# A change to a kernel

A Trainium2 kernel in Tile. Each change is traced through the code before it is run; then its result is given, and at the end why.

## The inputs

From the reference program:

~~~python
D_MODEL = 1024
BATCH = 1
SEQ = 256
DEPTH = 2
N_A_LAYERS = (DEPTH + 1) // 2
N_C_LAYERS = DEPTH // 2
D_FF = 4 * D_MODEL
EPS = 1e-6
NEG = -1e30
CONV_WIDTH = D_MODEL // 2
CONV_GROUPS = 8
CONV_K = 3
MLA_HEADS = 8
MLA_NOPE = 64
MLA_ROPE = 32
MLA_V = 64
MLA_KV_RANK = 256
MLA_Q_RANK = 3 * MLA_KV_RANK
ROPE_THETA = 10000.0
MLA_Q_BLOCK = 128
A_IN = 3 * CONV_WIDTH + MLA_Q_RANK + MLA_KV_RANK + MLA_ROPE
A_MIX = CONV_WIDTH + MLA_HEADS * MLA_V
NSA_HEADS = 16
NSA_GROUPS = 4
NSA_REP = NSA_HEADS // NSA_GROUPS
NSA_DH = 64
CMP_LEN = 32
CMP_STRIDE = 16
SLC_LEN = 64
N_SEL = 16
WINDOW = 512
NSA_Q_BLOCK = 32
FORCE_BONUS = 1e4
KV_W = NSA_GROUPS * NSA_DH
C_MIX = NSA_HEADS * NSA_DH
C_IN = C_MIX + 6 * KV_W + 3 * NSA_HEADS
CHUNK = 64
N_META = 16
PAD_FRONT = 128 - N_META
Q_BLOCK = 128
NORM_EPS = 1e-6
NEG_INF = -1e30
A_HEADS = 8
A_DIM = 64
IDX_HEADS = 8
IDX_DIM = 64
IDX_SCALE = (IDX_DIM ** -0.5) * (IDX_HEADS ** -0.5)
TOPK_MAX = 256
B_HEADS = 4
B_DK = 64
B_DV = 128
def setup_inputs(seed=0):
    out = dict(first_inputs(seed))
    for name, value in second_inputs(seed + 1).items():
        if name != "x":
            out[name + "_2"] = value
    return out
def setup_inputs(seed=0):
    import zlib
    import numpy as np
    out = dict(_drawn_inputs(seed))
    spreads = {}
    factors = {'a_q_norm': 6.515,
     'a_kv_norm': 4.178,
     'c_cmp_pe_k': 8.0,
     'rel_bias_2': 8.0,
     'norm_g_2': 3.895,
     'final_g_2': 2.878,
     'gla_gate_b_2': 5.421}
    for name, (base, spread) in spreads.items():
        noise = np.random.default_rng([zlib.crc32(name.encode()), seed]).standard_normal(out[name].shape)
        drawn = base * np.exp(spread * noise) if base else spread * noise
        out[name] = __import__('jax').numpy.asarray(drawn.astype(out[name].dtype))
    for name, factor in factors.items():
        out[name] = (out[name] * factor).astype(out[name].dtype)
    return out
~~~

## The kernel

This version passes the check below. Parts that the changes do not touch are left out, as marked.

~~~python
import math
from contextlib import ExitStack, nullcontext
import numpy as np
import concourse.bacc as _bacc
import concourse.bass as bass
import concourse.tile as _tile
from concourse import mybir
F32 = mybir.dt.float32
F32R = mybir.dt.float32r
AF = mybir.ActivationFunctionType
OP = mybir.AluOpType
AX = mybir.AxisListType
PSUM = bass.MemoryType.PSUM
D = 1024
SEQ = 256
META = 16
T2 = SEQ + META
# ... lines 18 to 24 left out
def _tiles(w, per=2):
# ... lines 26 to 68 left out
    for p, hs in enumerate(_nsa_heads()):
# ... lines 70 to 139 left out
def _prep_2(o, meta, rel_bias, norm_g, final_g, w_ab, w2, gb, w_out_ab, w_cd, w_out_cd):
# ... lines 141 to 152 left out
    cq, ck, cv, cg, dq, dk, dv, dg = np.split(w_cd, np.cumsum([256, 256, 512, 512, 512, 512, 512]).tolist(), 1)
# ... lines 154 to 202 left out
        self.tiles, self.w = tiles, tiles[0].shape[1]
# ... lines 204 to 215 left out
        self.ready, self.after = [], []
# ... lines 217 to 220 left out
        one = self.extra is not None and self.count % (RAWS + 1) == RAWS
# ... lines 222 to 248 left out
HALVES = slice(0, 64), slice(64, 128)
class K:
# ... lines 251 to 259 left out
        self.held = {}
        self.pools = {"d": pool("pd", 2, space=PSUM), "m": pool("pm", 2, space=PSUM), "w": pool("pw", 4, space=PSUM)}
    def psum(self, which):
        return self.pools[which].tile([128, 512], F32, tag="p" + which, name="p" + which)
    def mm(self, out, lhsT, rhs, start=True, stop=True):
        self.pe = self.nc.tensor.matmul(out, lhsT, rhs, start=start, stop=stop, skip_group_check=True).ins
# ... lines 266 to 274 left out
        self.nc.vector.tensor_tensor(lo, src, hi.bitcast(F32), op=OP.subtract)
    def start(self):
# ... lines 277 to 281 left out
        src = i["xT"].rearrange("p (k n) -> p k n", k=8)
# ... lines 283 to 291 left out
        self.ident, self.mean = cg[:, :128], cg[:, 128:129]
# ... lines 293 to 300 left out
    def row(self, n, tag="r", **k):
        return self.np_.tile([128, T2], F32, tag=tag, name=tag, **k)[:, :n]
    def pair(self, n, tag, **k):
        t = self.np_.tile([128, 2 * T2], F32, tag=tag, name=tag, **{"bufs": 3, **k})
        return t[:, :2 * n].rearrange("p (k n) -> p k n", k=2)
    def power(self, ms, scale, eps=None):
        nc = self.nc
        p, n = ms.shape
        r = self.np_.tile([128, 8], F32, tag="rc", name="rc", bufs=6)[:p, :n]
        if eps is None:
            self.first = nc.vector.tensor_scalar(r, ms, scale, EPS, op0=OP.mult, op1=OP.add).ins
        else:
            self.first = nc.vector.tensor_tensor(r, ms, eps, op=OP.add).ins
        nc.gpsimd.tensor_tensor(r, r, self.mhalf[:p, :n], op=OP.pow)
        return r
# ... lines 316 to 324 left out
        ps = self.psum("m")
# ... lines 326 to 345 left out
        self.sqs, self.tiles = [], (T_SEQ if n == SEQ else T_ALL, None)
# ... lines 347 to 354 left out
    def lead(self, two, third, hx, lx, n, outer=True):
        tiles, meta = self.tiles
        off = n - tiles[-1][1]
        ps = self.psum("m")
        sums = ps[:, 508:508 + len(tiles)]
# ... lines 360 to 377 left out
    def done(self, i, n, acc):
# ... lines 379 to 389 left out
        add = lambda e, a, b: e.tensor_tensor(self.sqs[a], self.sqs[a], self.sqs[b], op=OP.add)
# ... lines 391 to 399 left out
    def cross(self, x, g2, xh, xl, meta=None, eps=None):
        nc, xn = self.nc, self.xn
        ps = self.sums
# ... lines 403 to 408 left out
        self.st.after = [self.first, self.last]
# ... lines 410 to 413 left out
        row = ps[:, :SEQ]
        self.sqs, self.tiles = [], (T_SEQ, meta)
# ... lines 416 to 421 left out
        add = lambda k: after(nc.vector.tensor_tensor, xn[:, k], xn[:, k], x[:, k], op=OP.add)
# ... lines 423 to 435 left out
        self.st.after = [prev, last]
# ... lines 437 to 455 left out
        ps = self.psum("m")[:META, :1]
# ... lines 457 to 474 left out
    def proj(self, outs, ws, xh, xl, kt=8, hook=None, outer=False, order=None):
        tiles = [(m, o, st, *w) for ot, w in zip(outs, ws) for m, (o, st) in enumerate(ot)]
# ... lines 477 to 484 left out
    def take2(self, n, xh, xl, kt=8):
        ws = [self.st.take() for _ in range(n)]
        zs = [self.psum("d").rearrange("p (t n) -> p t n", t=2) for _ in range(n)]
# ... lines 488 to 490 left out
    def tiles2(self, n, xh, xl, s=slice(0, T2), banks="dd"):
        ws = [self.st.take() for _ in range(n)]
        ps = [[self.psum(b)[:, :s.stop - s.start] for b in banks[2 * i:2 * i + 2]] for i in range(n)]
        self.proj([[(p, True) for p in pp] for pp in ps], ws, lambda k: xh[:, k, s], lambda k: xl[:, k, s])
        return [p for pp in ps for p in pp]
    def mlp(self, xh, xl, before=None):
        nc = self.nc
        with self.tc.tile_pool(name="mlp", bufs=2) as mp:
            hs, res = {}, None
# ... lines 500 to 509 left out
            zs = [self.psum(b).rearrange("p (t n) -> p t n", t=2) for b in "ddww"]
            outs = [[(z[:, 0], True), (z[:, 1], False)] for z in zs]
            ws = [self.st.take(), self.st.take()]
# ... lines 513 to 533 left out
        ps = self.psum("m")[:, 508:510]
# ... lines 535 to 537 left out
        nc.vector.tensor_scalar(q, ps, EPS, None, op0=OP.add)
        nc.vector.scalar_tensor_tensor(self.eps, q, EPS, q, op0=OP.mult, op1=OP.mult)
    def lead2(self, xh, xl, outer=True):
        zs = [self.psum(b).rearrange("p (t n) -> p t n", t=2) for b in "ddww"]
        outs = [[(z[:, 0], True), (z[:, 1], False)] for z in zs]
        ws = [self.st.take(), self.st.take()]
# ... lines 544 to 562 left out
    def layer_a(self, xh, xl):
# ... lines 564 to 566 left out
        with tc.tile_pool(name="la", bufs=1) as lp, tc.tile_pool(name="la2", bufs=2) as l2, \
                tc.tile_pool(name="la3", bufs=3) as l3:
# ... lines 569 to 583 left out
            zs, r = self.lead2(xh, xl, outer=False)
# ... lines 585 to 617 left out
            held = {}
# ... lines 619 to 704 left out
    def mla_scores(self, p, qt, kt, mask, l3, bank):
        nc = self.nc
        sms = []
        for h in (2 * p, 2 * p + 1):
# ... lines 709 to 712 left out
            st = l3.tile([128, 4], F32, tag="st", name="st")
            for q, (a, b) in enumerate(((0, 128), (128, 384))):
                nc.vector.tensor_tensor_reduce(sm[:, a:b], s[:, a:b], mask[:, a:b], scale=1.0, scalar=3e38,
                                               op0=OP.add, op1=OP.min, accum_out=st[:, q:q + 1])
                nc.scalar.activation(sm[:, a:b], sm[:, a:b], AF.Exp, scale=-1.0, bias=st[:, q:q + 1],
                                     accum_out=st[:, 2 + q:3 + q])
# ... lines 719 to 748 left out
    def layer_c(self, xh, xl):
        nc, tc = self.nc, self.tc
        with tc.tile_pool(name="lc", bufs=1) as lp, tc.tile_pool(name="lc2", bufs=2) as l2:
# ... lines 752 to 764 left out
            zs, r = self.lead2(xh, xl)
# ... lines 766 to 866 left out
    def nsa_compress(self, ps, blk, w1, cw, half, kbd, vbd, lp):
# ... lines 868 to 894 left out
        nc.vector.tensor_copy(
            hr[64:128], hg[64:128].rearrange("p gp gg n -> p gp (gg n)")[:, :, None, :].broadcast_to([64, 2, 4, 32]))
# ... lines 897 to 901 left out
    def nsa_cmp(self, ps, gp, qt, kbd, cs, gt, pct, l2):
# ... lines 903 to 908 left out
        sm = l2.tile([128, 16, 16], F32, tag="scm", name="scm", bufs=1)
        sf = sm.rearrange("p a b -> p (a b)")
        st = l2.tile([128, 2, 16], F32, tag="st1", name="st1")
        nc.vector.tensor_tensor(sf, s, cs[:, 256 * gp:256 * gp + 256], op=OP.add)
        nc.vector.tensor_reduce(st[:, 0], sm, axis=AX.X, op=OP.min)
        nc.vector.tensor_tensor(sm, sm, st[:, 0, :, None].broadcast_to([128, 16, 16]), op=OP.subtract)
        nc.scalar.activation(sf, sf, AF.Exp, scale=-1.0)
        nc.vector.tensor_reduce(st[:, 1], sm, axis=AX.X, op=OP.add)
# ... lines 917 to 919 left out
        nc.vector.tensor_tensor(sm, sm, st[:, 1, :, None].broadcast_to([128, 16, 16]), op=OP.mult)
        s = ps[:, :256]
        for j in range(2):
            nc.tensor.transpose(s[:, 128 * j:128 * j + 128], sf[:, 128 * j:128 * j + 128], self.ident)
        nc.vector.tensor_copy(pct[:, gp].rearrange("p b c -> p (b c)"), s)
    def nsa_scores(self, p, q2, kh, kl, gt, l2, bank):
# ... lines 926 to 930 left out
        for gg in range(2):
            st = l2.tile([128, 2, 2, 2], F32, tag=f"st{gg}", name=f"st{gg}")
            h = HALVES[gg]
            pm = []
            for t in range(2):
# ... lines 936 to 940 left out
                pt = l2.tile([128, 2, t + 1, 128], F32, tag=f"pm{t}", name=f"pm{t}", bufs=3)
                pm.append(pt)
                bias = (cb[:, gg, 0:128] if t == 0 else cb[:, gg, 128:384]).rearrange("p (kt n) -> p kt n", n=128)
                for b in range(2):
                    o = pt[:, b]
                    nc.vector.tensor_tensor_reduce(o, s[:, b], bias, scale=1.0, scalar=3e38, op0=OP.add, op1=OP.min,
                                                   accum_out=st[:, 0, t, b:b + 1])
                    nc.scalar.activation(o, o, AF.Exp, scale=-1.0, bias=st[:, 0, t, b:b + 1],
                                         accum_out=st[:, 1, t, b:b + 1])
# ... lines 950 to 952 left out
            for t in range(2):
                for b in range(2):
                    if t and b:
                        nc.scalar.activation(pm[t][:, b], pm[t][:, b], AF.Copy, scale=f[:, t, b:b + 1])
                    else:
                        nc.vector.tensor_scalar(pm[t][:, b], pm[t][:, b], f[:, t, b:b + 1], None, op0=OP.mult)
            for b in range(2):
                tp = self.psum("m")
                for j, src in enumerate((pm[0][:, b, 0], pm[1][:, b, 0], pm[1][:, b, 1])):
                    nc.tensor.transpose(tp[:, 128 * j:128 * j + 128], src, self.ident)
# ... lines 963 to 965 left out
                else:
                    nc.scalar.activation(d, tp[:, :384], AF.Copy)
                pts[gg, b] = d
        return pts
    def nsa_out(self, p, pts, vt, vbd, pct, mh, ml):
        gp, r = p // 4, p % 4
        o = self.psum("m")[:, :SEQ]
        q = slice(32 * r, 32 * r + 32)
        self.mm(o, vbd[q, gp].rearrange("p g d -> p (g d)"), pct[q, gp].rearrange("p t n -> p (t n)"), True, False)
        for b in range(2):
            for kt in range(2):
                for gg in range(2):
                    c = 256 * b + 64 * (2 * gp + gg)
                    qs = slice(0, 256) if kt == 0 else slice(128, 256)
                    src = pts[gg, b][:, 0:256] if kt == 0 else pts[gg, b][:, 256:384]
                    self.mm(o[64 * gg:64 * gg + 64, qs], vt[:, kt, c:c + 64], src, False, b == 1 and kt == 1)
        self.hilo(mh[:, p], ml[:, p], o)
    def by_token(self, dst, tiles):
        nc = self.nc
        n = len(tiles)
        for t, (a, b) in enumerate(((0, 16), (16, 144), (144, 272))):
            ps = self.psum("m")
            for j, x in enumerate(tiles):
                nc.tensor.transpose(ps[:b - a, 128 * j:128 * j + 128], x[:, a:b], self.ident)
            if t == 1:
                nc.vector.tensor_copy(dst[:b - a, t], ps[:b - a, :128 * n])
            else:
                nc.scalar.activation(dst[:b - a, t], ps[:b - a, :128 * n], AF.Copy)
    def values(self, xh, xl, r, pool, l2, name):
        v = pool.tile([128, 3, 512], F32, tag="tok", name=name)
        tmp = []
        for b in range(2):
            for j, p in enumerate(self.tiles2(1, xh, xl)):
                f = l2.tile([128, T2], F32, tag=f"vf{j}", name=f"vf{j}")
                self.nc.vector.tensor_tensor(f, p, r, op=OP.mult)
                tmp.append(f)
        self.by_token(v, tmp)
        return v
    def rel_table(self, hot, rb):
        nc = self.nc
        ps = self.psum("w")[0:8, :400]
        self.mm(ps, rb[0:32], hot[0:32])
        v = self.np_.tile([8, 400], F32, tag="rv", name="rv", bufs=1)
# ... lines 1009 to 1012 left out
        nc.sync.dma_start(d2, d1.rearrange("h c -> (h c)")[None, :].broadcast_to([128, 3200]))
# ... lines 1014 to 1017 left out
    def layer_ab(self, xh, xl, x, g):
        nc, tc = self.nc, self.tc
        with tc.tile_pool(name="ab", bufs=1) as lp, tc.tile_pool(name="ab2", bufs=2) as l2:
# ... lines 1021 to 1025 left out
            mix = self.xt(T2, "mix")
            mk = [tile([128, wd], f"sc{t}") for t, wd in ((0, 144), (1, 272))]
            w = [self.st.take() for _ in range(2)]
# ... lines 1029 to 1032 left out
            def rest(hook):
                self.proj([[(ps[2], True), (ps[3], True)]], [self.st.take()], hx, lx, hook=hook)
                pq.extend(self.psum(b)[:, :T2] for b in "wm")
                self.proj([[(p, True) for p in pq]], [self.st.take()], hx, lx)
            _, r = self.lead(([[(zn, True)], [(ps[0], True), (ps[1], True)]], w), rest, hx, lx, T2)
# ... lines 1038 to 1048 left out
            for j, p in enumerate(pq):
# ... lines 1050 to 1052 left out
            for j, p in enumerate(self.tiles2(1, xh, xl)):
# ... lines 1054 to 1058 left out
                kd.append(kdj)
            self.by_token(kdt, kd)
            for dst, rr in ((ak, r), (aq, rq)):
                for b in range(2):
                    for j, p in enumerate(self.tiles2(1, xh, xl)):
                        nc.vector.tensor_tensor(dst[:, 2 * b + j], p, rr, op=OP.mult)
            avt = self.values(xh, xl, r, l2, l2, "avt")
            def silu(dst):
                for j, p in enumerate(self.tiles2(1, xh, xl)):
                    z = l2.tile([128, T2], F32, tag="sz", name="sz")
                    nc.vector.tensor_tensor(z, p, rh, op=OP.mult)
                    nc.scalar.activation(dst[:, j], z, AF.Tanh)
                    nc.vector.scalar_tensor_tensor(dst[:, j], dst[:, j], 1.0, z, op0=OP.add, op1=OP.mult)
            mh, ml = self.xg("xh", F32R, T2), self.xg("xl", F32R, T2)
            silu(mix[:, 0:2])
            with tc.tile_pool(name="dsa", bufs=2) as dp:
# ... lines 1075 to 1078 left out
                def attn(p):
                    self.dsa_out(p, *pts.pop(p), avt, vb, smt, mix, dp)
                    parts.append(p)
                def gla(j):
                    self.gla(j, qg, kg, kdt, bvt, dec, cau, mix, dp)
                    parts.extend((4 + 2 * j, 5 + 2 * j))
                parts = []
# ... lines 1086 to 1089 left out
                silu(mix[:, 4:6])
                attn(1)
                scores(2)
                silu(mix[:, 2:4])
                attn(2)
                gla(0)
                ps = [self.psum("w")[:, :T2] for _ in range(4)]
                scores(3, "d")
                silu(mix[:, 6:8])
                gla(1)
                for k in parts:
                    self.hilo(mh[:, k], ml[:, k], mix[:, k])
                attn(3)
                self.hilo(mh[:, 3], ml[:, 3], mix[:, 3])
                self.show("mixh", mh.bitcast(F32))
                hx, lx = lambda k: mh[:, k], lambda k: ml[:, k]
                self.proj([[(ps[0], True), (ps[1], True)], [(ps[2], True), (ps[3], True)]],
                          [self.st.take() for _ in range(2)], hx, lx, outer=True, order=parts)
                yh, yl = self.ag("akq", F32R), self.ag("gs", F32R)
                self.sqs, self.tiles = [], (T_ALL, None)
                for b in range(4):
                    for j, p in enumerate(ps[2 * b:2 * b + 2] if b < 2 else
                                          self.tiles2(1, mh, ml, banks="dd" if b == 2 else "mm")):
                        k = 2 * b + j
                        nc.vector.tensor_tensor(x[:, k], x[:, k], p, op=OP.add)
                        self.split(x[:, k], g[:, k:k + 1], yh[:, k], yl[:, k])
                    self.sqs.append(self.square(x[:, 2 * b:2 * b + 2], T2))
                return yh, yl
    def decays(self, nz, eb, en, ed, gp):
# ... lines 1119 to 1122 left out
        one = tile([128, 1], "one")
        nc.vector.memset(one, 1.0)
        for j in range(2):
            p = self.psum("m")[:, :T2]
            self.mm(p, w2[96:112, 128 * j:128 * j + 128], nz[96:112])
            nc.vector.tensor_scalar(zz[:, j], p, gb[:, j:j + 1], None, op0=OP.add)
# ... lines 1129 to 1131 left out
        nc.vector.scalar_tensor_tensor(la, zz, 0.0, la, op0=OP.min, op1=OP.subtract)
        for j in range(2):
            for a, b in ((0, 16), (16, 80), (80, 144), (144, 208), (208, 272)):
                nc.vector.tensor_tensor_scan(bc[:, j, a:b], one.broadcast_to([128, b - a]), la[:, j, a:b],
                                             initial=0.0, op0=OP.mult, op1=OP.add)
# ... lines 1137 to 1139 left out
        for j in range(2):
            nc.vector.tensor_tensor(ed[:, j, 0:16], bc[:, j, 15:16].broadcast_to([128, 16]), bc[:, j, 0:16],
                                    op=OP.subtract)
            bv4 = bc[:, j, 16:].rearrange("p (c n) -> p c n", n=64)
            nc.vector.tensor_tensor(ed[:, j, 16:].rearrange("p (c n) -> p c n", n=64),
                                    bv4[:, :, 63:64].broadcast_to([128, 4, 64]), bv4, op=OP.subtract)
# ... lines 1146 to 1150 left out
    def select(self, nz, ps, r, mk, iq, gp, l2):
# ... lines 1152 to 1159 left out
        for t in range(2):
            nc.tensor.transpose(p[:, 8 * t:8 * t + 8], nz[64:72, 16 + 128 * t:144 + 128 * t], self.ident[64:72, 64:72])
        nc.vector.tensor_scalar(iw.rearrange("p a b -> p (a b)"), p[:, :16], 64 ** -0.5 * 8 ** -0.5, None,
                                op0=OP.mult)
        for t, sc in enumerate(mk):
            wd = sc.shape[1]
            for h in range(8):
                hs = slice(64 * (h % 2), 64 * (h % 2) + 64)
                p = self.psum("w")[:, :wd]
                self.mm(p, iq[hs, h // 2, 16 + 128 * t:144 + 128 * t], ik[hs, :wd])
# ... lines 1170 to 1173 left out
                else:
                    nc.vector.scalar_tensor_tensor(sc, rl, iw[:, t, h:h + 1], sc, op0=OP.mult, op1=OP.add)
            nc.vector.memset(sc[0:64, wd - 64:wd], -BIG)
            m8 = gp.tile([128, 8], F32, name=f"m8{t}")
            for _ in range(8):
# ... lines 1179 to 1181 left out
    def gla(self, j, qg, kg, kdt, bvt, dec, cau, mix, gp):
        nc = self.nc
        pc = [self.psum("w"), self.psum("w")]
        st = gp.tile([128, 4, 128], F32, tag="gst", name="gst", bufs=1)
        for c in range(4):
# ... lines 1187 to 1192 left out
            src = pc[bank][:, col:col + 128]
            if c == 0:
                nc.vector.tensor_copy(st[:, 0], src)
            else:
                nc.vector.scalar_tensor_tensor(st[:, c], st[:, c - 1], dec[:, j, c:c + 1], src,
                                               op0=OP.mult, op1=OP.add)
        os_, ss, sm = [], gp.tile([128, 4], F32, tag="gss", name="gss"), gp.tile([16, 2], F32, tag="gsm", name="gsm")
        jk = gp.tile([128, 128], F32, tag="gjk", name="gjk")
        for hf in range(2):
            h = 2 * j + hf
            hs = slice(64 * hf, 64 * hf + 64)
            p = self.psum("w")
            for t in range(2):
                ts = slice(16 + 128 * t, 144 + 128 * t)
                self.mm(p[:, 128 * t:128 * t + 128], kg[hs, j, ts], qg[hs, j, ts])
            self.mm(p[0:16, 256:272], kg[hs, j, 0:16], qg[hs, j, 0:16])
            at = gp.tile([128, 272], F32, tag="gat", name="gat")
            nc.vector.tensor_tensor(at[:, 0:256].rearrange("p (t n) -> p t n", t=2),
                                    p[:, 0:256].rearrange("p (t n) -> p t n", t=2),
                                    cau[:, None, :].broadcast_to([128, 2, 128]), op=OP.mult)
            nc.vector.tensor_tensor(at[0:16, 256:272], p[0:16, 256:272], cau[0:16, 0:16], op=OP.mult)
            o = self.psum("w")[:, :384]
            vs = slice(128 * h, 128 * h + 128)
            for t in range(2):
                self.mm(o[:, 128 * t:128 * t + 128], at[:, 128 * t:128 * t + 128], bvt[:, 1 + t, vs], t == 0, False)
            self.mm(o[0:16, 256:384], at[0:16, 256:272], bvt[0:16, 0, vs], False, False)
            for c in range(4):
                self.mm(o[64 * (c % 2):64 * (c % 2) + 64, 128 * (c // 2):128 * (c // 2) + 128],
                        qg[hs, j, 16 + 64 * c:80 + 64 * c], st[hs, c], False, c >= 2)
            ob = gp.tile([128, 384], F32, tag="gob", name="gob")
            nc.vector.tensor_copy(ob[:, 0:256], o[:, 0:256])
            nc.vector.tensor_copy(ob[0:16, 256:384], o[0:16, 256:384])
            for t in range(2):
                nc.scalar.activation(jk, ob[:, 128 * t:128 * t + 128], AF.Square, accum_out=ss[:, 2 * hf + t:2 * hf + t + 1])
            nc.scalar.activation(jk[0:16], ob[0:16, 256:384], AF.Square, accum_out=sm[:, hf:hf + 1])
            os_.append(ob)
        rs, rm = self.power(ss, 1.0 / 128), self.power(sm, 1.0 / 128)
        for hf in range(2):
            h = 2 * j + hf
            dg = gp.tile([128, 272], F32, tag="gdg", name="gdg")
            for t in range(2):
                nc.vector.tensor_scalar(dg[:, 128 * t:128 * t + 128], self.ident, rs[:, 2 * hf + t:2 * hf + t + 1], None,
                                        op0=OP.mult)
            nc.vector.tensor_scalar(dg[0:16, 256:272], self.ident[0:16, 0:16], rm[:, hf:hf + 1], None, op0=OP.mult)
            oT = self.psum("m")[:, :T2]
            for t in range(2):
                ts = slice(128 * t, 128 * t + 128)
                self.mm(oT[:, 16 + 128 * t:144 + 128 * t], os_[hf][:, ts], dg[:, ts], t == 0, False)
            self.mm(oT[:, 0:16], os_[hf][0:16, 256:384], dg[0:16, 256:272], False, True)
            nc.vector.tensor_tensor(mix[:, 4 + h], oT, mix[:, 4 + h], op=OP.mult)
    def dsa_meta(self, aq, ak, avt, skew, rep, half, dp):
# ... lines 1244 to 1246 left out
        vb = dp.tile([32, 4, 2, 64], F32, tag="vb", name="vb", bufs=1)
# ... lines 1248 to 1250 left out
        tm = dp.tile([16, 8, 16], F32, tag="tm", name="tm", bufs=1)
        nc.sync.dma_start(tm, skew[0:16, :, 144:160])
        pm = [self.psum("w"), self.psum("w")]
        sm = dp.tile([16, 8, 16], F32, tag="sm", name="sm", bufs=1)
        s2 = dp.tile([16, 2, 8], F32, tag="s2", name="s2", bufs=1)
        for h in range(8):
            hs = slice(64 * (h % 2), 64 * (h % 2) + 64)
            self.mm(pm[h % 2][0:16, 16 * (h // 2):16 * (h // 2) + 16], aq[hs, h // 2, 0:16], ak[hs, h // 2, 0:16])
        for g in range(2):
            nc.vector.tensor_tensor(sm[:, g::2], pm[g][0:16, 0:64].rearrange("p (a b) -> p a b", b=16),
                                    tm[:, g::2], op=OP.add)
        nc.vector.tensor_reduce(s2[:, 0], sm, axis=AX.X, op=OP.min)
        nc.vector.tensor_tensor(sm, sm, s2[:, 0, :, None].broadcast_to([16, 8, 16]), op=OP.subtract)
        nc.scalar.activation(sm, sm, AF.Exp, scale=-1.0)
        nc.vector.tensor_reduce(s2[:, 1], sm, axis=AX.X, op=OP.add)
        nc.vector.reciprocal(s2[:, 1], s2[:, 1])
        nc.vector.tensor_tensor(sm, sm, s2[:, 1, :, None].broadcast_to([16, 8, 16]), op=OP.mult)
        p = self.psum("m")
        for h in range(8):
            nc.tensor.transpose(p[0:16, 16 * h:16 * h + 16], sm[:, h], self.ident[0:16, 0:16])
        smt = dp.tile([16, 8, 16], F32, tag="smt", name="smt", bufs=1)
        nc.vector.tensor_copy(smt.rearrange("p a b -> p (a b)"), p[0:16, :128])
        return vb, smt
    def dsa_scores(self, pr, aq, ak, skew, mk, dp, bank):
# ... lines 1275 to 1277 left out
        for g in range(2):
            h = 2 * pr + g
            hs = slice(64 * g, 64 * g + 64)
            tt = dp.tile([128, T2], F32, tag="tt", name="tt")
            nc.sync.dma_start(tt, skew[:, h])
            st = dp.tile([128, 4], F32, tag="st", name="st", bufs=4)
            bs = []
            for t, wd in ((0, 144), (1, 272)):
                s = self.psum(bank)[:, :wd]
                self.mm(s, aq[hs, pr, 16 + 128 * t:144 + 128 * t], ak[hs, pr, :wd])
                b = dp.tile([128, wd], F32, tag=f"b{t}", name=f"b{t}")
                bs.append(b)
                nc.gpsimd.tensor_tensor(b, tt[:, T2 - wd:], mk[t], op=OP.add)
                nc.vector.tensor_tensor_reduce(b, s, b, scale=1.0, scalar=3e38, op0=OP.add, op1=OP.min,
                                               accum_out=st[:, t:t + 1])
                nc.scalar.activation(b, b, AF.Exp, scale=-1.0, bias=st[:, t:t + 1], accum_out=st[:, 2 + t:3 + t])
            nc.vector.reciprocal(st[:, 2:4], st[:, 2:4])
            for t, b in enumerate(bs):
# ... lines 1296 to 1299 left out
            for j, src in enumerate((bs[0][:, 16:144], bs[1][:, 16:144], bs[1][:, 144:272])):
                nc.tensor.transpose(p[:, 128 * j:128 * j + 128], src, self.ident)
# ... lines 1302 to 1304 left out
            else:
                nc.scalar.activation(pt, p[:, :384], AF.Copy)
            pts.append(pt)
        p = self.psum("m")
        for t in range(2):
            nc.tensor.transpose(p[0:32, 128 * t:128 * t + 128], pmeta[:, t].rearrange("p a b -> p (a b)"), self.ident)
        pmt = dp.tile([32, 256], F32, tag="pmt", name="pmt")
        nc.scalar.activation(pmt, p[0:32, :256], AF.Copy)
        return pts, pmt
    def dsa_out(self, pr, pts, pmt, avt, vb, smt, mix, dp):
        nc = self.nc
        o = self.psum("m")[:, :T2]
        self.mm(o[:, 16:272], vb[:, pr].rearrange("p a b -> p (a b)"), pmt, True, False)
        cols = [slice(64 * (2 * pr + g), 64 * (2 * pr + g) + 64) for g in range(2)]
# ... lines 1319 to 1322 left out
        for g in range(2):
            self.mm(o[64 * g:64 * g + 64, 0:16], avt[0:16, 0, cols[g]], smt[:, 2 * pr + g], False, True)
        nc.vector.tensor_tensor(mix[:, pr], o, mix[:, pr], op=OP.mult)
# ... lines 1326 to 1330 left out
    def layer_cd(self, xh, xl, x):
        nc, tc = self.nc, self.tc
        BF = mybir.dt.bfloat16
        S = slice(16, T2)
        with tc.tile_pool(name="cd", bufs=1) as lp, tc.tile_pool(name="cd2", bufs=2) as l2, \
                tc.tile_pool(name="cd4", bufs=4) as l4:
            tile = lambda shape, name: lp.tile(shape, F32, name=name)
            ccd = tile([128, 2 * T2 + 3 * 128 + 66], "ccd")
            nc.sync.dma_start(ccd, self.i["ccd"])
            big = self.xg("xl", F32, T2).rearrange("p a b -> p (a b)")
            dect, ck = [big[:, a:b].rearrange("p (k n) -> p k n", n=T2) for a, b in ((0, 4 * T2), (4 * T2, 6 * T2))]
            cq = big[:, 6 * T2:6 * T2 + 2 * SEQ].rearrange("p (k n) -> p k n", n=SEQ)
            nc.sync.dma_start(dect, self.i["cdec"].rearrange("p (h n) -> p h n", h=4))
            cuts = np.cumsum([0, T2, T2, 128, 128, 128, 64, 2]).tolist()
            cos, sin, perm, anti, mask, rep, half = [ccd[:, a:b] for a, b in zip(cuts, cuts[1:])]
# ... lines 1346 to 1354 stand in the diff
            dkr = big[:, :4 * T2].rearrange("p (k n) -> p k n", n=T2)
            dq = big[:, 4 * T2:4 * T2 + 4 * SEQ].rearrange("p (k n) -> p k n", n=SEQ)
            ps = [self.psum(b)[:, :T2] for b in "ddwwww"]
            pdq = [p[:, :SEQ] for p in ps[4:]]
            w = [self.st.take() for _ in range(2)]
            hx, lx = lambda k: xh[:, k], lambda k: xl[:, k]
            _, r = self.lead(([[(ps[0], True), (ps[1], True)], [(ps[2], True), (ps[3], True)]], w),
                             lambda hook: self.proj([[(p, True) for p in pdq]], [self.st.take()],
                                                    lambda k: xh[:, k, S], lambda k: xl[:, k, S], hook=hook),
                             hx, lx, T2)
            rk = tile([128, T2], "rk")
            nc.vector.tensor_scalar(rk, r, 0.125, None, op0=OP.mult)
            dk = []
            for j in range(4):
                f = l2.tile([128, T2], F32, tag=f"vf{j % 2}", name=f"dk{j}")
                nc.vector.tensor_tensor(f, ps[j], r, op=OP.mult)
                dk.append(f)
            dvr = tile([128, 2, 512], "dvr")
            dkt = l2.tile([128, 3, 512], F32, tag="tok", name="dkt")
            self.by_token(dkt, dk)
            for j in range(4):
                p = self.psum("w")[:, :T2]
                c = slice(128 * j, 128 * j + 128)
                nc.tensor.transpose(p[:, 0:128], dkt[:, 2, c], anti)
                nc.tensor.transpose(p[:, 128:256], dkt[:, 1, c], anti)
                nc.tensor.transpose(p[:, 256:272], dkt[0:16, 0, c], anti[0:16, 112:128])
                if j % 2 == 0:
                    nc.vector.tensor_copy(dkr[:, j], p)
                else:
                    nc.scalar.activation(dkr[:, j], p, AF.Copy)
            for b in range(2):
# ... lines 1386 to 1392 stand in the diff
                    nc.vector.tensor_tensor(z, p, r[:, S], op=OP.mult)
                    nc.scalar.activation(dst[:, j], z, AF.Sigmoid)
                    nc.gpsimd.tensor_tensor(dst[:, j], dst[:, j], z, op=OP.mult)
            def rotary(dst, rr, s):
                for j, q in enumerate(self.tiles2(1, xh, xl, s)):
                    n = s.stop - s.start
                    z = l2.tile([128, T2], F32, tag="sz", name="rz")[:, :n]
                    nc.vector.tensor_tensor(z, q, rr[:, s], op=OP.mult)
                    p = self.psum("w")[:, :n]
                    self.mm(p, perm, z)
                    nc.vector.tensor_tensor(dst[:, j], p, sin[:, s], op=OP.mult)
# ... lines 1404 to 1410 stand in the diff
                    p = self.psum("w")
                    for k in range(4):
                        nc.tensor.transpose(p[:, 128 * k:128 * k + 128],
                                            x[:, 4 * hf + k, 16 + 128 * t:144 + 128 * t], self.ident)
                    nc.scalar.activation(xtok[:, t, 512 * hf:512 * hf + 512], p, AF.Copy)
            mix = self.xt(SEQ, "mix2")
            dvt = self.values(xh, xl, r, l2, l2, "dvt")
            for t in range(2):
                p = self.psum("w")
                self.mm(p, anti, dvt[:, 1 + t])
                nc.scalar.activation(dvr[:, t], p, AF.Copy)
            p = self.psum("w")[0:64]
            self.mm(p, rep[0:16], dvt[0:16, 0])
            vb = tile([64, 4, 2, 64], "vb")
# ... lines 1425 to 1496 stand in the diff
            P = 2 * q + pr
            o = self.psum("m")[:, :SEQ]
            self.mm(o, vb[32 * pr:32 * pr + 32, P].rearrange("p a b -> p (a b)"), wm[32 * pr:32 * pr + 32], True, False)
            cols = [slice(64 * (2 * P + f), 64 * (2 * P + f) + 64) for f in range(2)]
            for f in range(2):
                self.mm(o[64 * f:64 * f + 64], dvr[:, 0, cols[f]], wts[2 * P + f][:, 0:256], False, False)
# ... lines 1503 to 1550 stand in the diff
        acc = [[self.psum(b)[:, :d - c] for b, c, d in zip("wwd", cut, cut[1:])] for cut in cuts]
        ws = {}
        for b, t in ((0, 0), (0, 1), (1, 0), (1, 1), (2, 0), (3, 0), (2, 1), (3, 1)):
            if t == 0:
                ws[b] = self.st.take()
            hi, lo = ws[b]
            ts = slice(128 * t, 128 * t + 128)
            for p, c, d in zip(acc[t], cuts[t], cuts[t][1:]):
                for k in range(2):
                    s = slice(k * D + c, k * D + d)
                    kk = LAST[2 * b + k]
                    self.mm3(p, mh[:, kk, ts], ml[:, kk, ts], hi[:, s], lo[:, s], b + k == 0, 2 * b + k == 7)
        st = tile([128, 2, 4], "fst")
        junk = self.pair(SEQ, "sq", bufs=4).rearrange("p k n -> p (k n)")
        for t in range(2):
            n = len(cuts[t]) - 1
            for i, (c, d) in enumerate(zip(cuts[t], cuts[t][1:])):
                y, p = xt[:, t, c:d], acc[t][i]
                add = nc.vector.tensor_tensor(y, y, p, op=OP.add).ins
                sq = nc.scalar.activation(junk[:, :d - c], y, AF.Square, accum_out=st[:, t, i:i + 1]).ins
            ts = None
            with self.tc.issue_after(add):
                ts = nc.vector.tensor_scalar(st[:, t, 3:4], st[:, t, 0:1], st[:, t, 1:2], D * EPS, op0=OP.add,
                                             op1=OP.add).ins
                if n == 3:
                    ts = nc.vector.tensor_tensor(st[:, t, 3:4], st[:, t, 3:4], st[:, t, 2:3], op=OP.add).ins
            r = self.np_.tile([128, 8], F32, tag="rc", name="rc", bufs=6)[:, :1]
# ... lines 1578 to 1583 left out
            with self.tc.issue_after(ts), self.tc.issue_after(sq):
                nc.vector.scalar_tensor_tensor(y, y, r, fg[:, 512 - h:1024 - h], op0=OP.mult, op1=OP.mult)
                nc.scalar.activation(z, z, AF.Copy, scale=r)
# ... lines 1587 to 1591 left out
    def run(self):
# ... lines 1593 to 1595 left out
        self.st = Stream(self.tc, self.raw, self.hi, self.lo, blocks)
        x = self.start()
        nc.scalar.activation(self.np_.tile([128, 8], F32, tag="rc", name="rc", bufs=6), self.mhalf, AF.Exp)
# ... lines 1599 to 1623 left out
    def second(self, x, xh, xl):
        with self.tc.tile_pool(name="ag", bufs=1) as self.agp:
# ... lines 1626 to 1640 left out
~~~

## The check

Each version is built for the chip and then run in the instruction-level simulator with its race detector on. The run must end, and the outputs must be finite and agree with the reference within bounds. A version can fail by a data race, a semaphore race, a deadlock, NaN or inf, wrong values, a read of memory that it has not written, or a refusal by the build. The simulator fills memory that was never written with NaN and refuses most reads of bytes that still belong to an earlier tile. Tile gives a tile its slot at its first write; tiles of one tag take their slots in the order in which the code first writes them, while other ready work may be reordered; a deadlock over slots is found when the kernel is built.

## Change 1, to the kernel above

~~~diff
--- before.py
+++ after.py
@@ -1346,9 +1346,10 @@
             mkb, idb = lp.tile([128, 128], BF, name="mkb"), lp.tile([128, 128], BF, name="idb")
             nc.gpsimd.tensor_copy(mkb, mask)
             nc.gpsimd.tensor_copy(idb, self.ident)
-            es = [tile([128, T2], f"es{i}") for i in range(4)]
+            es = [tile([128, T2 + 144], f"es{i}") for i in range(4)]
             for e in es:
                 nc.gpsimd.memset(e[:, 0:1], 1.0)
+                nc.gpsimd.memset(e[:, T2:T2 + 1], 1.0)
             zero = tile([128, 1], "zero")
             nc.gpsimd.memset(zero, 0.0)
             big = self.xg("xh", F32, T2).rearrange("p a b -> p (a b)")
@@ -1386,7 +1387,7 @@
                 for j, p in enumerate(self.tiles2(1, xh, xl, S) if b else pdq):
                     nc.vector.tensor_tensor(dq[:, 2 * b + j], p, rk[:, S], op=OP.mult)
             wts = {}
-            stick = lambda h: self.stick_head(h, dq, dkr, idb, mkb, es, zero, wts, l2, l4)
+            stick = lambda p: self.stick_pair(p, dq, dkr, idb, mkb, es, zero, wts, l2, l4)
             def silu(dst):
                 for j, p in enumerate(self.tiles2(1, xh, xl, S)):
                     z = l2.tile([128, T2], F32, tag="sz", name="sz")[:, :SEQ]
@@ -1404,7 +1405,6 @@
                     nc.gpsimd.tensor_tensor(z, z, cos[:, s], op=OP.mult)
                     nc.gpsimd.tensor_tensor(dst[:, j], dst[:, j], z, op=OP.add)
             stick(0)
-            stick(1)
             xtok = self.xp.tile([128, 8 * T2], F32, tag="x", name="xtok")[:, :2 * D].rearrange("p (t d) -> p t d", t=2)
             for t in range(2):
                 for hf in range(2):
@@ -1425,72 +1425,71 @@
             for g in range(2):
                 nc.vector.tensor_scalar(vb[:, :, g], p.rearrange("p (a b c) -> p a b c", a=4, b=2)[:, :, g],
                                         half[0:64, g:g + 1], None, op0=OP.mult)
-            stick(2)
+            stick(1)
             silu(mix[:, 4:6])
-            stick(3)
             rotary(ck, rk, slice(0, T2))
             self.stick_out(0, wts, vb, dvr, mix, l2)
-            stick(4)
+            stick(2)
             rotary(cq, r, S)
-            stick(5)
             cvt = self.values(xh, xl, r, l2, l2, "cvt")
-            ret = lambda h: self.retention(h, ck, cq, cvt, dect, l2)
-            stick(6)
+            ret = lambda j: self.retention(j, ck, cq, cvt, dect, l2)
+            stick(3)
+            silu(mix[:, 6:8])
             ret(0)
-            silu(mix[:, 6:8])
-            stick(7)
-            ret(1)
             silu(mix[:, 0:2])
             self.stick_out(1, wts, vb, dvr, mix, l2)
-            for h in range(2):
-                self.retention_out(h, mix, l2)
-            ret(2)
-            ret(3)
+            ret(1)
+            self.retention_out(0, mix, l2)
             fg = l2.tile([128, 3, 512], F32, tag="tok", name="fg").rearrange("p a b -> p (a b)")[:, :D]
             nc.sync.dma_start(fg, self.i["fg"])
             nc.gpsimd.tensor_scalar(fg, fg, math.sqrt(D), None, op0=OP.mult)
             silu(mix[:, 2:4])
-            for h in range(2, 4):
-                self.retention_out(h, mix, l2)
+            self.retention_out(1, mix, l2)
             mh, ml = self.ag("akq", F32R)[:, :, :SEQ], self.ag("gs", F32R)[:, :, :SEQ]
             for k in LAST:
                 self.hilo(mh[:, k], ml[:, k], mix[:, k])
             self.finish(xtok, mh, ml, fg, tile)
-    def stick_head(self, h, dq, dkr, idb, mkb, es, zero, wts, l2, l4):
-        nc = self.nc
-        hs = slice(64 * (h % 2), 64 * (h % 2) + 64)
-        if h % 4 == 0:
-            wts["m", h // 4] = l2.tile([128, 2, 4, 16], F32, tag="wm", name="wm")
-        wm = wts["m", h // 4]
-        ws = []
-        for t, n in ((0, 144), (1, 272)):
-            z = self.psum("w")[:, :n]
-            self.mm(z, dq[hs, h // 2, 128 * t:128 * t + 128], dkr[hs, h // 2, T2 - n:], True, False)
-            self.mm(z[:, 0:128], idb, mkb, False, True)
-            b = l2.tile([128, n], F32, tag=f"be{t}", name=f"be{t}")
-            om = l2.tile([128, n], F32, tag=f"om{t}", name=f"om{t}")
+    def stick_pair(self, pr, dq, dkr, idb, mkb, es, zero, wts, l2, l4):
+        nc = self.nc
+        if pr % 2 == 0:
+            wts["m", pr // 2] = l2.tile([128, 2, 4, 16], F32, tag="wm", name="wm")
+        wm = wts["m", pr // 2]
+        zs = [self.psum("w")[:, :T2 + 144] for _ in range(2)]
+        parts = (1, 0, T2), (0, T2, T2 + 144)
+        for t, a, b in parts:
+            for z, hs in zip(zs, HALVES):
+                self.mm(z[:, a:b], dq[hs, pr, 128 * t:128 * t + 128], dkr[hs, pr, T2 - b + a:], t == 1, False)
+        for t, a, b in parts:
+            for z in zs:
+                self.mm(z[:, a:a + 128], idb, mkb, False, t == 0)
+        for f, z in enumerate(zs):
+            h = 2 * pr + f
+            om = l2.tile([128, T2 + 144], F32, tag="om", name="om")
+            be = l2.tile([128, T2 + 144], F32, tag="be", name="be")
             nc.scalar.activation(om, z, AF.Sigmoid, scale=-1.0)
-            nc.scalar.activation(b, z, AF.Sigmoid)
-            e = es[(2 * h + t) % 4]
-            nc.vector.tensor_tensor_scan(e[:, 1:n], om[:, 0:n - 1], zero.broadcast_to([128, n - 1]), initial=1.0,
-                                         op0=OP.mult, op1=OP.add)
-            nc.gpsimd.tensor_tensor(wm[:, t, h % 4], b[:, n - 16:], e[:, n - 16:n], op=OP.mult)
-            nc.gpsimd.tensor_tensor(b[:, :n - 16], b[:, :n - 16], e[:, :n - 16], op=OP.mult)
-            ws.append(b)
-        p = self.psum("m")
-        for j, src in enumerate((ws[0][:, 0:128], ws[1][:, 128:256], ws[1][:, 0:128])):
-            nc.tensor.transpose(p[:, 128 * j:128 * j + 128], src, self.ident)
-        w = l4.tile([128, 384], F32, tag="wt", name="wt")
-        if h % 2 == 0:
-            nc.vector.tensor_copy(w, p[:, :384])
-        else:
-            nc.scalar.activation(w, p[:, :384], AF.Copy)
-        wts[h] = w
+            nc.scalar.activation(be, z, AF.Sigmoid)
+            e = es[h % 4]
+            for t, a, b in parts:
+                nc.vector.tensor_tensor_scan(e[:, a + 1:b], om[:, a:b - 1], zero.broadcast_to([128, b - a - 1]),
+                                             initial=1.0, op0=OP.mult, op1=OP.add)
+            ends = [v[:, 128:].rearrange("p (t n) -> p t n", t=2)[:, :, 128:] for v in (be, e)]
+            nc.vector.tensor_tensor(wm[:, :, h % 4], ends[0], ends[1], op=OP.mult)
+            nc.vector.tensor_tensor(be[:, :400], be[:, :400], e[:, :400], op=OP.mult)
+            p = self.psum("m")
+            for j, src in enumerate((be[:, 272:400], be[:, 128:256], be[:, 0:128])):
+                nc.tensor.transpose(p[:, 128 * j:128 * j + 128], src, self.ident)
+            w = l4.tile([128, 384], F32, tag="wt", name="wt")
+            if f == 0:
+                nc.vector.tensor_copy(w, p[:, :384])
+            else:
+                nc.scalar.activation(w, p[:, :384], AF.Copy)
+            wts[h] = w
     def stick_out(self, q, wts, vb, dvr, mix, l2):
         nc = self.nc
         p = self.psum("m")[0:64]
         for t in range(2):
-            nc.tensor.transpose(p[:, 128 * t:128 * t + 128], wts["m", q][:, t].rearrange("p a b -> p (a b)"), self.ident)
+            nc.tensor.transpose(p[:, 128 * t:128 * t + 128], wts["m", q][:, 1 - t].rearrange("p a b -> p (a b)"),
+                                self.ident)
         wm = l2.tile([64, 256], F32, tag="wmt", name="wmt")
         nc.vector.tensor_copy(wm, p[:, :256])
         for pr in range(2):
@@ -1503,48 +1502,59 @@
             for f in range(2):
                 self.mm(o[64 * f:64 * f + 64, 128:256], dvr[:, 1, cols[f]], wts[2 * P + f][:, 256:384], False, True)
             nc.vector.tensor_tensor(mix[:, 4 + P], o, mix[:, 4 + P], op=OP.mult)
-    def retention(self, h, ck, cq, cvt, dect, rp):
-        nc = self.nc
-        hs = slice(64 * (h % 2), 64 * (h % 2) + 64)
-        j = h // 2
-        p = self.psum("w")
-        pm = self.psum("w")[0:16, :SEQ]
-        self.mm(p[:, 0:256], ck[hs, j, 16:144], cq[hs, j])
-        self.mm(p[:, 256:384], ck[hs, j, 144:272], cq[hs, j, 128:256])
-        self.mm(pm, ck[hs, j, 0:16], cq[hs, j])
-        at = rp.tile([128, 384], F32, tag="at", name="at")
-        am = rp.tile([16, 256], F32, tag="am", name="am")
-        nc.vector.tensor_tensor(at[:, 0:256], p[:, 0:256], dect[:, h, 0:256], op=OP.mult)
-        nc.vector.tensor_tensor(at[:, 256:384], p[:, 256:384], dect[:, h, 0:128], op=OP.mult)
-        nc.vector.tensor_tensor(am, pm, dect[0:16, h, 16:272], op=OP.mult)
-        vs = slice(128 * h, 128 * h + 128)
-        o = self.psum("w")[:, :256]
-        for t in range(2):
-            ot = o[:, 128 * t:128 * t + 128]
-            self.mm(ot, at[:, 128 * t:128 * t + 128], cvt[:, 1, vs], t == 0, False)
-            self.mm(ot, am[:, 128 * t:128 * t + 128], cvt[0:16, 0, vs], False, t == 0)
-        self.mm(o[:, 128:256], at[:, 256:384], cvt[:, 2, vs], False, True)
-        ob = rp.tile([128, 2, 128], F32, tag="rob", name="rob", bufs=2)
-        st = rp.tile([128, 4], F32, tag="rst", name="rst")
+    def retention(self, j, ck, cq, cvt, dect, rp):
+        nc = self.nc
+        ps = [self.psum("w") for _ in range(2)]
+        pm = self.psum("m")[0:16]
+        for f, hs in enumerate(HALVES):
+            self.mm(ps[f][:, 0:256], ck[hs, j, 16:144], cq[hs, j], True, False)
+        for f, hs in enumerate(HALVES):
+            self.mm(ps[f][:, 256:384], ck[hs, j, 144:272], cq[hs, j, 128:256], False, True)
+        for f, hs in enumerate(HALVES):
+            self.mm(pm[:, 256 * f:256 * f + 256], ck[hs, j, 0:16], cq[hs, j], f == 0, f == 1)
+        am = rp.tile([16, 2, 256], F32, tag="am", name="am", bufs=1)
+        nc.vector.tensor_tensor(am, pm.rearrange("p (f n) -> p f n", f=2), dect[0:16, 2 * j:2 * j + 2, 16:272],
+                                op=OP.mult)
+        ob = rp.tile([128, 4, 128], F32, tag="rob", name="rob", bufs=2)
+        st = rp.tile([128, 8], F32, tag="rst", name="rst")
         jk = rp.tile([128, 128], F32, tag="rjk", name="rjk")
-        for t in range(2):
-            nc.scalar.activation(ob[:, t], o[:, 128 * t:128 * t + 128], AF.Copy, accum_out=st[:, t:t + 1])
-        nc.vector.tensor_scalar(st[:, 0:2], st[:, 0:2], 1.0 / 128, None, op0=OP.mult)
-        for t in range(2):
-            nc.vector.tensor_scalar(ob[:, t], ob[:, t], st[:, t:t + 1], None, op0=OP.subtract)
-            nc.scalar.activation(jk, ob[:, t], AF.Square, accum_out=st[:, 2 + t:3 + t])
-        rs = self.power(st[:, 2:4], 1.0 / 128)
-        dg = rp.tile([128, 2, 128], F32, tag="rdg", name="rdg")
-        for t in range(2):
-            nc.vector.tensor_scalar(dg[:, t], self.ident, rs[:, t:t + 1], None, op0=OP.mult)
-        self.held[h] = ob, dg
-    def retention_out(self, h, mix, rp):
-        nc = self.nc
-        ob, dg = self.held.pop(h)
-        oT = self.psum("m")[:, :SEQ]
-        for t in range(2):
-            self.mm(oT[:, 128 * t:128 * t + 128], ob[:, t], dg[:, t])
-        nc.vector.tensor_tensor(mix[:, h], oT, mix[:, h], op=OP.mult)
+        o = self.psum("w")
+        for f in range(2):
+            h = 2 * j + f
+            vs = slice(128 * h, 128 * h + 128)
+            for t in range(2):
+                c = 256 * f + 128 * t
+                self.mm(o[:, c:c + 128], am[:, f, 128 * t:128 * t + 128], cvt[0:16, 0, vs], c == 0, False)
+        for f in range(2):
+            h = 2 * j + f
+            vs = slice(128 * h, 128 * h + 128)
+            at = rp.tile([128, 384], F32, tag="at", name="at")
+            nc.vector.tensor_tensor(at[:, 0:256], ps[f][:, 0:256], dect[:, h, 0:256], op=OP.mult)
+            nc.vector.tensor_tensor(at[:, 256:384], ps[f][:, 256:384], dect[:, h, 0:128], op=OP.mult)
+            for t in range(2):
+                c = 256 * f + 128 * t
+                self.mm(o[:, c:c + 128], at[:, 128 * t:128 * t + 128], cvt[:, 1, vs], False, False)
+            self.mm(o[:, c:c + 128], at[:, 256:384], cvt[:, 2, vs], False, f == 1)
+        for i in range(4):
+            nc.scalar.activation(ob[:, i], o[:, 128 * i:128 * i + 128], AF.Copy, accum_out=st[:, i:i + 1])
+        nc.vector.tensor_scalar(st[:, 0:4], st[:, 0:4], 1.0 / 128, None, op0=OP.mult)
+        for i in range(4):
+            nc.vector.tensor_scalar(ob[:, i], ob[:, i], st[:, i:i + 1], None, op0=OP.subtract)
+            nc.scalar.activation(jk, ob[:, i], AF.Square, accum_out=st[:, 4 + i:5 + i])
+        rs = self.power(st[:, 4:8], 1.0 / 128)
+        dg = rp.tile([128, 4, 128], F32, tag="rdg", name="rdg", bufs=1)
+        for i in range(4):
+            nc.vector.tensor_scalar(dg[:, i], self.ident, rs[:, i:i + 1], None, op0=OP.mult)
+        self.held[j] = ob, dg
+    def retention_out(self, j, mix, rp):
+        nc = self.nc
+        ob, dg = self.held.pop(j)
+        oT = self.psum("m")
+        for i in range(4):
+            self.mm(oT[:, 128 * i:128 * i + 128], ob[:, i], dg[:, i])
+        for f in range(2):
+            h = 2 * j + f
+            nc.vector.tensor_tensor(mix[:, h], oT[:, 256 * f:256 * f + 256], mix[:, h], op=OP.mult)
     def finish(self, xt, mh, ml, fg, tile):
         nc = self.nc
         cuts = (0, 512, 1024), (0, 512, 768, 1024)
~~~

### Trace

1. The hunks in order.
- `es` tiles grow to [128, 416], with a second memset at column 272.
- `stick` now calls `stick_pair`, and the early `stick(1)` goes.
- The call order changes: four pairs, `ret(0)`, `ret(1)`, `retention_out(0)` after `ret(1)`.
- `stick_pair`: two "w" banks of 416 columns, new tags `om` and `be`, `wm` written by VectorE.
- `stick_out` reads `wm[:, 1 - t]`.
- `retention(j)`: `ps` in two "w" banks, `pm` in one "m" bank, `o` in "w". Tags `am` and `rdg` get bufs=1; `rob` and `rst` double in width.
- `retention_out(j)`: four matmuls into one "m" bank.

2. Shapes in `stick_pair`. `parts` = (1, 0, 272), (0, 272, 416). For t=1, `T2 - b + a` = 0, so the key slice is 272 wide. For t=0 it is 272 − 416 + 272 = 128, so 144 wide, equal to the old `T2 - n:` with n=144. A row of 416 fp32 is 1664 bytes, inside one 2 KiB bank.

3. Written-bits in each `z`. The t=1 matmul has start True, clears the bank and writes 0:272. The t=0 matmul has start False, finds 272:416 clear and overwrites. The mask matmuls add onto 0:128 and 272:400, both with bits set. The two halves use row tiles 0 and 64, but `zip(zs, HALVES)` sends each to its own bank. Only ScalarE reads `z`. The sums equal the old ones.

4. Scans and products. The scans write `e[:, 1:272]` and `e[:, 273:416]`; the memsets cover columns 0 and 272, so all 416 columns are written. `v[:, 128:]` has 288 columns, split 2 × 144, and `[:, :, 128:]` selects 256:272 and 400:416. These are the meta columns of t=1 and then t=0, so `wm` is stored in reversed t order and `1 - t` in `stick_out` undoes it. `wm` is computed before `be[:, :400]` is multiplied in place over 256:272, and that read-then-write is a tracked tile dependency. The transposes read 272:400, 128:256 and 0:128, matching `ws[0][:, 0:128]`, `ws[1][:, 128:256]`, `ws[1][:, 0:128]`.

5. Slots for `wt` (4) and `wm` (2). Pairs 0 and 1 write four `wt` tiles, `stick_out(0)` reads them, pairs 2 and 3 write four more, and `stick_out(1)` reads those. `wm` has two tiles in two slots. `stick_out(1)` multiplies `mix[:, 6:8]`, written by `silu(mix[:, 6:8])` just after `stick(3)`. `retention_out(1)` follows `silu(mix[:, 2:4])`. Each reader has its writer earlier in the code.

6. Does `rdg` with bufs=1 form a cycle? The order is `ret(0)`, `ret(1)`, `retention_out(0)`. The `dg` of j=1 needs the slot held by j=0, freed by the four matmuls of `retention_out(0)`. Those need `ob` 0 (`rob` bufs=2, separate slot), `dg` 0 and an "m" slot for `oT`. The previous "m" tiles are the two `o` of `stick_out(1)` and `pm` of `ret(1)`. `pm` is released once `am` of j=1 is written, which needs `am` of j=0 released by the matmuls of `ret(0)`. None of this waits on `dg` 1, which is first written only at the end of `ret(1)`. Since other ready work may be reordered, `retention_out(0)` can run first and the slot frees.

7. "w" slots in `retention`: `ps[0]`, `ps[1]`, `o` are three of four, first written in that order. `ps[f]` is released after `at`, which has two slots freed by matmuls into `o`. `o` has its slot by then. No cycle forms.

8. Written-bits in `retention`. `ps[f]`: start on 0:256, then 256:384 overwrites on clear bits. `o`: c = 0, 128, 256, 384, with start only at c=0 over all 128 partitions, so the other three overwrite. The `at` matmuls add. After the t loop c = 256f + 128, so the `cvt[:, 2]` term lands on the second token block: 128:256 for f=0, 384:512 for f=1. This matches the old `o[:, 128:256]`. In `retention_out` each matmul has start True on disjoint columns and nothing accumulates, so the data stays. `power(st[:, 4:8])` uses 4 of 8 columns.

9. The new `pm` tile. `pm = self.psum("m")[0:16]` is one bank. The loop issues, back to back:
- f=0: lhsT `ck[0:64, j, 0:16]`, rhs `cq[0:64, j]`, output `pm[:, 0:256]`.
- f=1: lhsT `ck[64:128, j, 0:16]`, rhs `cq[64:128, j]`, output `pm[:, 256:512]`.
The row tile follows the operands' start partition, so these are rows 0 and 64, both with K=64 and M=16. Both write partitions 0:16, quadrant 0, of the same bank. The written-bits are right: f=1 overwrites clear columns.

10. Is anything ordering those two writes? The Trainium skill, "TensorE: Matmul & The Clock Gate", states that matmuls in distinct row groups run concurrently, starting a few ns apart, although they start and end in program order. The Trainium skill, "PSUM — Partial Sum Buffer", states that different row tiles cannot access one bank at the same time, that software must synchronize them, and that two such writes of one tiling mode into one bank and quadrant raise a collision error. Tile gives two TensorE instructions queue order only, which does not suffice across row tiles. The column ranges are disjoint and f=1 reads only `ck` and `cq`, both complete, so no data dependency puts a wait between them. Before the change each head had its own `pm = self.psum("w")`. `dsa_meta` separates the same case with `pm[h % 2]`. The change removes that separation, so the pair collides from `ret(0)` onward.

11. Other row-tile mixes. In `o`, the four `am` matmuls all start at partition 0 with K=16, and the `at` matmuls start at partition 0 and overlap the same columns as accumulations. `ps[f]` and `zs` keep one half per bank. The new VectorE instructions take two SBUF inputs that both start at partition 0, and `am` takes one PSUM input and one SBUF input.

12. Space. `es` grows by 4 × 576 = 2304 bytes per partition. `om` and `be` total 2 × 2 × 1664 = 6656, the same as the old four tags (2 × 2 × (576 + 1088)). `am` stays at 2048 and `rdg` at 2048. `rob` grows from 2048 to 4096. The net growth is about 4.4 KiB; the total cannot be formed, because the other pools are left out.

13. Weighing. Indices, written-bits and values hold in `stick_pair`, `stick_out` and `retention`. The `rdg` slot order closes through reordering, and an SBUF overflow at build is possible but not shown. The pair of matmuls into `pm` comes from row tiles 0 and 64 into one bank and quadrant, adjacent in the queue with no wait, on every schedule. The forecast is a PSUM bank conflict at the first `retention` call; whether the builder already refuses it is not shown by the printed lines.

Verdict before the run: it fails with a data race (chance of passing: 22 in 100).

### Result

The version failed with a data race.

~~~text
PsumBankConflict: PSUM bank conflict (core 0): PE WRITE(pm_11166) and the earlier PE WRITE(pm_11166) both use PSUM bank 2, partitions 0-31, and nothing orders them: the earlier instruction is PE instruction #6939 and engine PE is only synchronized with PE instructions through #6909. PSUM collision: two Tensor Engine matmuls from different row tiles (stationary operands at SBUF partitions 0 and 64, tiling mode 64x32) write the same PSUM bank quadrant (partitions 0-15 and 0-15) without ordering. The PE array runs different row tiles of one tiling mode concurrently; on trn2 this is NRT error 1004 (PSUM_COLLISION) at 4 or more fp32 columns per matmul and silently wrong sums at 1-2 columns.
Prior Instruction I-11171 :  PE Matmult out=[dt.float32@pm_11166_set:[[512, 16], [1, 256]]] in=[dt.float32@xl_10021_set+1632:[[2176, 64], [1, 256]], dt.float32@xl_10021_set+1088:[[2176, 64], [1, 16]]] start_tensor_calc=True stop_tensor_calc=False tile_size=(64, 32) tile_position=(0, 0) 
Current Instruction I-11172 :  PE Matmult out=[dt.float32@pm_11166_set+256:[[512, 16], [1, 256]]] in=[dt.float32@xl_10021_set+140896:[[2176, 64], [1, 256]], dt.float32@xl_10021_set+140352:[[2176, 64], [1, 16]]] start_tensor_calc=False stop_tensor_calc=True tile_size=(64, 32) tile_position=(64, 0)  update:S[PE_49]+=2
~~~

## Trying a fix

Steps 9 and 10 found this: I-11171 at tile_position (0, 0) and I-11172 at (64, 0) both write pm_11166, bank 2, quadrant 0; PE is synchronized only through #6909, before #6939. Each head needs its own `pm` bank, and "m" has two.

~~~diff
--- before.py
+++ after.py
@@ -1506,5 +1506,5 @@
         nc = self.nc
         ps = [self.psum("w") for _ in range(2)]
-        pm = self.psum("m")[0:16]
+        pm = [self.psum("m")[0:16, :SEQ] for _ in range(2)]
         for f, hs in enumerate(HALVES):
             self.mm(ps[f][:, 0:256], ck[hs, j, 16:144], cq[hs, j], True, False)
@@ -1512,8 +1512,8 @@
             self.mm(ps[f][:, 256:384], ck[hs, j, 144:272], cq[hs, j, 128:256], False, True)
         for f, hs in enumerate(HALVES):
-            self.mm(pm[:, 256 * f:256 * f + 256], ck[hs, j, 0:16], cq[hs, j], f == 0, f == 1)
+            self.mm(pm[f], ck[hs, j, 0:16], cq[hs, j])
         am = rp.tile([16, 2, 256], F32, tag="am", name="am", bufs=1)
-        nc.vector.tensor_tensor(am, pm.rearrange("p (f n) -> p f n", f=2), dect[0:16, 2 * j:2 * j + 2, 16:272],
-                                op=OP.mult)
+        for f in range(2):
+            nc.vector.tensor_tensor(am[:, f], pm[f], dect[0:16, 2 * j + f, 16:272], op=OP.mult)
         ob = rp.tile([128, 4, 128], F32, tag="rob", name="rob", bufs=2)
         st = rp.tile([128, 8], F32, tag="rst", name="rst")
~~~

Each row tile now writes its own bank, as `ps[f]` already does, and `am` receives the same products. The new risk is that both "m" slots are held until the two `am` writes end. The tiles before them come from transposes and `stick_out(1)`, and `oT` follows after `am`, so no cycle appears. SBUF is unchanged and the failing version already built. A later fault in `finish` or in values may still be hidden. Chance of passing: 88 in 100.

The patched version passed the check.

The run confirms that separate `pm` banks remove the conflict, that both "m" slots free in time, and that no later fault was hidden in `finish` or in the values; the patched version was not run on a chip. The patch cures the fault and adds no wait between the two matmuls. It gives up the shared `pm` bank and the single multiply into `am`.

## Why change 1 failed

The rule comes from the message and from the Trainium skill, "PSUM — Partial Sum Buffer", which agree: different row tiles of one tiling mode may not write one bank and quadrant unsynchronized, and at 4 or more fp32 columns per matmul this raises error 1004. These matmuls write 256 columns each, so a chip would be harmed too (not run). Before the change each `retention` call handled one `hs` and took its own `pm`, so one row tile wrote each bank.

The trace in hindsight. Step 10 decided it, on the operands set out in step 9. One number of step 12 is off: 2304 bytes for `es` and 2048 for `rob` make 4352 bytes, about 4.3 KiB, not 4.4, which changes nothing in the forecast. Step 12 left the space total unformed. The result settles that the build accepted the space, found no slot deadlock over `rdg` with bufs=1, and did not refuse the pair itself. The patched version keeps `rdg` with bufs=1 and the same SBUF tiles. The message's offsets in `xl`, 1088 for `ck` (4 * 272) and 1632 for `cq` (6 * 272), are those of `j` = 0, so the pair is in `ret(0)`, as steps 10 and 13 said.

To carry over. When a change merges two heads so that their matmuls share one PSUM tile, list each matmul's operand start partition and output bank and quadrant. Matmuls from different row tiles of one tiling mode, such as those that start at partitions 0 and 64 here, need separate PSUM tiles, or a wait or an explicit drain between them, when they write one quadrant of one bank, even when their columns are disjoint.
